# A change to a kernel

A Trainium2 kernel in raw Bass for eight cores. Each change is traced through the code before it is run; then its result is given, and at the end why.

## The inputs

From the reference program:

~~~python
D_MODEL = 1024
BATCH = 8
SEQ = 2048
DEPTH = 1
D_MIX = D_MODEL
CONV_DIM = D_MIX // 2
CONV_KSIZE = 3
SB_HEADS = 8
SB_HEAD_DIM = 64
SB_DIM = SB_HEADS * SB_HEAD_DIM
Q_BLOCK = 128
D_FF = 4 * D_MODEL
N_MOD = 6
EPS = 1e-6
IN_SPLITS = (CONV_DIM, 2 * CONV_DIM, 3 * CONV_DIM,
             3 * CONV_DIM + SB_DIM, 3 * CONV_DIM + 2 * SB_DIM)
D_IN = 3 * CONV_DIM + 3 * SB_DIM
def setup_inputs(seed: int = 0) -> dict:
    key = jax.random.key(seed)
    ks = jax.random.split(key, 20)
    f32 = jnp.float32
    nrm = lambda k, shape, s: jax.random.normal(k, shape, f32) * s
    return {
        "x": nrm(ks[0], (BATCH, SEQ, D_MODEL), 1.0),
        "c": nrm(ks[1], (BATCH, D_MODEL), 1.0),
        "w_ada": nrm(ks[2], (D_MODEL, N_MOD * D_MODEL), D_MODEL ** -0.5),
        "b_ada": nrm(ks[3], (N_MOD * D_MODEL,), 0.01),
        "norm1_g": 1.0 + nrm(ks[4], (D_MODEL,), 0.02),
        "w_in": nrm(ks[5], (D_MODEL, D_IN), D_MODEL ** -0.5),
        "conv_w": nrm(ks[6], (CONV_KSIZE, CONV_DIM), CONV_KSIZE ** -0.5),
        "q_norm_g": 1.0 + nrm(ks[7], (SB_HEAD_DIM,), 0.02),
        "k_norm_g": 1.0 + nrm(ks[8], (SB_HEAD_DIM,), 0.02),
        "conv_out_g": 1.0 + nrm(ks[9], (CONV_DIM,), 0.02),
        "attn_out_g": 1.0 + nrm(ks[10], (SB_DIM,), 0.02),
        "w_out": nrm(ks[11], (D_MIX, D_MODEL), D_MIX ** -0.5),
        "norm2_g": 1.0 + nrm(ks[12], (D_MODEL,), 0.02),
        "w_ff1": nrm(ks[13], (D_MODEL, D_FF), D_MODEL ** -0.5),
        "w_ff2": nrm(ks[14], (D_FF, D_MODEL), D_FF ** -0.5),
    }
~~~

## The kernel

This version passes the check below. Parts that the changes do not touch are left out, as marked.

~~~python
import numpy as np
import ml_dtypes
import concourse.bass as bass
import concourse.mybir as mybir
from contextlib import ExitStack
from concourse.bass_utils import run_bass_kernel_spmd
F32 = mybir.dt.float32
BF16 = mybir.dt.bfloat16
AF = mybir.ActivationFunctionType
ALU = mybir.AluOpType
S = 2048
D = 1024
DIN = 3072
DFF = 4096
NTT = 4
EPS = 1e-6
KB = 1024
NV = 96
V_C, V_BADA, V_G1, V_G2, V_CONV, V_GQ, V_GK, V_GMIX = 0, 8, 56, 64, 72, 84, 85, 86
C_ID, C_TRI, C_COMP, C_BLK, C_ONES, C_NEGM = 0, 128, 256, 384, 512, 640
SM_MODT = 0
SM_A1, SM_S1, SM_A2, SM_S2 = 48, 56, 64, 72
SM_SC32 = 80
SM_SS1, SM_RS1, SM_SS2, SM_RS2 = 88, 104, 120, 136
SM_SSM, SM_RSM = 152, 184
SM_HALO = 216
SM_C64, SM_EPS = 250, 251
UNITS = []
# ... lines 29 to 32 left out
NU = len(UNITS)
COMPS = [sum(1 for u in UNITS[:n] if u[2] > 0) for n in range(NU + 1)]
def qlo_of(n):
    i, c, kb = UNITS[n]
    return max(0, kb - 4 * i) * 128
FSTEPS = [(0, 0), (1, 0), (2, 0), (3, 0)] + [(q, t) for q in (3, 0, 1, 2) for t in (1, 2, 3)]
COST = {"T": 1.2, "Q": 4, "QB": 1.5, "V": 4, "C": 4, "SC": 1, "SA": 1, "A": 8, "B": 4, "O": 4, "N": 1.2, "F1": 4, "F2": 4, "W": 5, "NS": 2, "NN": 2}
GROUPS = ("T", "Q", "QB", "V", "C", "SC", "SA", "A", "B", "O", "N", "F1", "F2")
RATES = (9.8, 9.6, 9.2, 9.0)
PB_PRE = (0, 1, 2, 3, 4, 5, 6, 7)
PB_MID = (5, 6, 7)
def conv_tasks(t):
    return [("C", t, j, p, h) for j in range(4) for p in range(3) for h in range(2)]
def qv_tasks(t):
    out = []
    for m in range(4):
        out += [("Q", t, m, 0), ("Q", t, m, 1), ("V", t, m, 0), ("V", t, m, 1), ("Q", t, 4 + m, 0), ("Q", t, 4 + m, 1)]
    return out
def norm1_tasks(t):
    return [("X", t, 0), ("X", t, 1)] + [("T", t, kc) for kc in range(8)]
def mix(a, b):
    a = [a[i:i + 2] for i in range(0, len(a), 2)]
    b = [b[i:i + 2] for i in range(0, len(b), 2)]
    pos = [((i + 0.5) / len(a), 0, x) for i, x in enumerate(a)] + [((i + 0.5) / len(b), 1, x) for i, x in enumerate(b)]
    pos.sort(key=lambda e: e[:2])
    return [x for e in pos for x in e[2]]
def out_tasks(t):
    return [("O", t, tbi, fh, p) for tbi in range(4) for fh in range(2) for p in range(2)]
def norm2_tasks(t):
    return [("NN", t, b) for b in range(4)] + [("N", t, kc) for kc in range(8)]
def f1_tasks(s):
    return [("F1", s, ffc, h) for ffc in range(8) for h in range(2)]
def f2_tasks(s):
    return [("F2", s, tbi, fh, h) for tbi in range(4) for fh in range(2) for h in range(2)]
def follow(task):
    k = task[0]
    if k == "X":
        return [(("XR",) + task[1:], 2 if task[1] > 1 else 1), (("XN",) + task[1:], 3 if task[1] > 1 else 2)]
    if k == "Q" and task[3] == 1:
        return [(("QB",) + task[1:3], 1)]
    if k == "C" and task[3:] == (2, 1):
        return [(("SC",) + task[1:3], 2)]
    if k == "O" and task[3:] == (1, 1):
        out = [(("NS",) + task[1:3], 2)]
        if task[2] == 3:
            out += [(("NR", task[1]), 3)]
        return out
    return []
def needs(task):
    k, t = task[0], task[1] if len(task) > 1 else 0
    if k == "X":
        if t > 1 and task[2]:
            return [(("XN", t, 0), 1)]
        return [(("T", t - 1, 7), 1)] if t else []
    if k == "T":
        out = [(("XN", t, 1), 1)]
        if t == 0:
            out += [(("A", 1 if task[2] < 4 else 3), 0)]
        if t >= 2:
            out += [(("C", t - 2, 3, 2, 1), 0)]
        return out
    if k in ("Q", "V"):
        return [(("T", t, 7), 1)]
    if k == "C":
        return [(("T", t, 7), 1)]
    if k == "A":
        return [(("XN", 0, 1), 0)] + ([(("T", 0, 3), 0)] if t >= 2 else [])
    if k == "AF":
        return [(("B", 9, 1), 1)]
    if k == "W":
        return [(("B", 5, 1), 1), (("QB", 3, 7), 1), (("V", 3, 3, 1), 1), (("XN", 3, 1), 2)] + ([(("W", t - 2), 2)] if t >= 2 else [])
    if k == "B":
        return ([(("B", t - 1, task[2]), 4)] if t > 4 else []) + ([(("W", 7), 4)] if t == 10 else [])
    if k == "RS":
        return [(("SC", t, 3), 1), (("SA", t, 3), 1)]
    if k == "O":
        return [(("RS", t), 1), (("W", 7), 1)]
    if k == "NN":
        return [(("NR", t), 1)] + ([(("N", t - 1, 7), 1)] if t else [(("NN", 0, task[2] - 1), 1)] if task[2] else [])
    if k == "N":
        out = [(("NN", t, 3), 1), (("AF",), 1)]
        if t == 3:
            out += [(("O", 3, 3, 1, 1), 1)]
        return out
    if k == "F1":
        return [(("N", FSTEPS[t][1], 7), 1)] + ([(("C", 3, 3, 2, 1), 6)] if t == 0 else [])
    if k == "F2":
        return [(("F1", t, 7, 1), 2), (("B", 11, 1), 1)]
    return []
def plan():
    sched, placed, later = [], {}, {}
    def place(task, step):
        sched[step].append(task)
        assert task not in placed
        placed[task] = step
        for f, lag in follow(task):
            later.setdefault(step + lag, []).append(f)
    def ready(task, step):
        return all(p in placed and placed[p] + lag <= step for p, lag in needs(task))
    def run(queue, step, quota, mid=False):
        while len(sched) <= step:
            sched.append([])
        used = 0.0
        late = later.pop(step, [])
        for task in [x for x in late if x[0] not in ("QB", "SC", "SA")]:
            place(task, step)
        late = [x for x in late if x[0] in ("QB", "SC", "SA")]
        used += sum(COST[x[0]] for x in late)
        i = 0
        blocked = set()
        while i < len(queue) and used < quota:
            task = queue[i]
            k = task[0]
            opened = sum(1 for x in placed if x[0] == "Q" and x[3] == 0 and ("QB",) + x[1:3] not in placed)
            wait = k == "Q" and task[3] == 0 and opened > (0 if mid else 2)
            if ready(task, step) and not wait and k not in blocked and not (k in ("F1", "F2") and blocked & {"F1", "F2"}):
                place(queue.pop(i), step)
                used += COST.get(k, 0)
                if k in ("Q", "V", "C", "F1", "F2") and task[-1] == 0:
                    queue.insert(0, queue.pop(i))
                    i = 0
                    blocked.clear()
                if k in ("Q", "V", "C", "F1", "F2") and task[-1] == 1:
                    while late:
                        place(late.pop(0), step)
                continue
            blocked.add(k)
            i += 1
            if len(blocked) > 3:
                break
        while late:
            place(late.pop(0), step)
        sched[step].sort(key=lambda e: e[0] in ("X", "XR", "XN", "W", "NN"))
        return used
# ... lines 167 to 174 left out
    first = step
    c0, c1, c2, c3 = conv_tasks(0), conv_tasks(1), conv_tasks(2), conv_tasks(3)
    trans = lambda t: [("T", t, kc) for kc in range(8)]
    q = mix(qv_tasks(1), c0[:6]) + c0[6:] + trans(2) + mix(qv_tasks(2), c1[:10]) + c1[10:] + trans(3) + mix(qv_tasks(3), c2)
    q += mix([("W", kc) for kc in range(8)], c3) + [("RS", 0)] + out_tasks(0) + [("B", ci, h) for ci in (10, 11) for h in range(2)] + norm2_tasks(0)
    xq = [("X", t, p) for t in (2, 3) for p in (0, 1)]
    rs = [("RS", 1), ("RS", 2)]
    bs = [("B", ci, h) for ci in range(4, 10) for h in range(2)] + [("AF",)]
    for s in range(4):
        q += f1_tasks(s) + f2_tasks(s)
    sa = {}
    credit = 0
    for n, (i, c, kb) in enumerate(UNITS):
        if kb == 0:
            sa[first + n + 6] = ("SA", i, c)
    for n in range(NU + 6):
        s = first + n
        w = (512 - qlo_of(n)) / 512 if n < NU else 0.5
        if s in sa:
            later.setdefault(s, []).append(sa[s])
        credit = min(credit + RATES[UNITS[min(n, NU - 1)][0]] * (0.35 + w) / 1.2, 14)
        if xq and ready(xq[0], s):
            q.insert(0, xq.pop(0))
        if rs and ready(rs[0], s):
            q.insert(0, rs.pop(0))
        if bs and n >= 6 and ready(bs[0], s):
            q.insert(0, bs.pop(0))
        credit -= run(q, s, credit, True)
    step = first + NU + 6
    mid_end = step
    q += rs + [("RS", 3)]
# ... lines 206 to 218 left out
    for n, (i, c, kb) in enumerate(UNITS):
# ... lines 220 to 222 left out
    return sched, first, mid_end, placed
SCHED, FIRST, MID_END, PLACED = plan()
NSTEP = len(SCHED)
def on_act(task):
    k = task[0]
    if k == "T":
        return task[1] == 0 and task[2] < 4
    if k == "N":
        return task[1] > 0 and task[2] % 2 == 0
    if k == "F1":
        return task[1] >= 4
    return k == "QB"
def count():
    fill, aev, vev, bank, free = {}, {}, {}, {}, {}
# ... lines 237 to 239 left out
    held = {}
    tick = 0
    for step in range(NSTEP):
        for task in SCHED[step]:
# ... lines 244 to 247 left out
            if g not in bank:
                if step < FIRST:
                    cand = [b for b in PB_PRE if b not in held]
                elif step < MID_END:
                    cand = [b for b in PB_MID if b not in held]
# ... lines 253 to 274 left out
    for step in range(NSTEP + 1):
        for task in (SCHED[step - 1] if step else []):
# ... lines 277 to 295 left out
            if k == "X" and task[1] > 0 or k == "XN":
                nv += 2
# ... lines 298 to 310 left out
            if k == "C":
                nv += (1, 6, 2)[task[3]]
# ... lines 313 to 320 left out
FILL, AEV, VEV, BANK, FREE = count()
LASTP = max(FILL[g] for g in FILL if PLACED.get(g, PLACED.get(g + (1,), 0)) < FIRST)
def build(nc):
    di = lambda n, s, d: nc.dram_tensor(n, s, d, kind="ExternalInput").ap()
# ... lines 325 to 330 left out
    wout_d = di("w_out", [D, D], F32)
    wff1_d = di("w_ff1", [D, DFF], F32)
    wff2_d = di("w_ff2", [DFF, D], F32)
    out_d = nc.dram_tensor("out", [S, D], F32, kind="ExternalOutput").ap()
    es = ExitStack()
    sb = lambda n, s, d: es.enter_context(nc.sbuf_tensor(n, s, d))
    sem = lambda n: es.enter_context(nc.semaphore(n))
    AR = sb("arena", [128, 202 * KB // 2], BF16)
# ... lines 339 to 343 left out
    PS = [es.enter_context(nc.psum_tensor("ps%d" % i, [128, 1024], F32)) for i in range(4)]
    def bank(b):
        return PS[b // 2][:, (b % 2) * 512:(b % 2) * 512 + 512]
    def bank_bf(b):
        return PS[b // 2][:, (b % 2) * 512:(b % 2) * 512 + 256].bitcast(BF16)
    def pair(k):
        return PS[k][:].rearrange("p (a b) -> p a b", b=512)
    def view(off, shape, dt):
        n = 1
        for d_ in shape[1:]:
            n *= d_
        a = AR[:, off // 2:(off + n * (4 if dt == F32 else 2)) // 2]
        if dt == F32:
            a = a.bitcast(F32)
        if len(shape) == 3:
            a = a.rearrange("p (a b) -> p a b", b=shape[2])
        return a
    sm = lambda o, n=1: small[:, o:o + n]
    ident = cbf[:, C_ID:C_ID + 128]
    TRI = cbf[:, C_TRI:C_TRI + 128]
    COMP = cbf[:, C_COMP:C_COMP + 128]
    BLK = cbf[:, C_BLK:C_BLK + 128]
    ONES = cbf[:, C_ONES:C_ONES + 128]
    NEGM = cbf[:, C_NEGM:C_NEGM + 128]
# ... lines 368 to 385 left out
    acc = view(186 * KB, [128, 512], F32)
    ysq = view(188 * KB, [128, 512], BF16)
    cu = view(189 * KB, [128, 2 + 512], F32)
# ... lines 389 to 393 left out
    wo32 = xs
    gate2_b = g1b
    RING_OFF = [120, 128, 136, 152, 40, 48, 56, 64]
# ... lines 397 to 406 left out
    def x1(t, tbi):
        return x1_0[tbi // 2][:, tbi % 2, :] if t == 0 else x1_t[t][:, tbi, :]
    ZP, BP, OB = pair(0), pair(1), 4
# ... lines 410 to 412 left out
    ld_xs = [sem("ld_xs_%d" % i) for i in range(2)]
    ld_wa0 = [sem("ld_wa0_%d" % i) for i in range(2)]
    ld_wq, ld_wk, ld_wv, ld_wcon = [sem(n) for n in ("ld_wq", "ld_wk", "ld_wv", "ld_wcon")]
    ld_wo = [sem("ld_wo%d" % i) for i in range(2)]
    ld_x1 = [sem("ld_x1_%d" % i) for i in range(4)]
    ld_ring = [sem("ld_ring%d" % i) for i in range(8)]
    a_sc, v_scb, v_const, v_mod1 = [sem(n) for n in ("a_sc", "v_scb", "v_const", "v_mod1")]
    p_fill, a_ev, v_ev = [sem(n) for n in ("p_fill", "a_ev", "v_ev")]
# ... lines 421 to 424 left out
    QBS = sorted((g for g in FILL if g[0] == "QB"), key=lambda g: FILL[g])
    QIDX = {g[1:]: n for n, g in enumerate(QBS)}
    SAS = sorted((g for g in FILL if g[0] == "SA"), key=lambda g: FILL[g])
    SCS = sorted((g for g in FILL if g[0] == "SC"), key=lambda g: FILL[g])
# ... lines 429 to 431 left out
    def ring_of(s):
        if s < 4:
            return 0, s + 1
        return {3: (0, 4), 0: (4, 1), 1: (0, 5), 2: (4, 2)}[FSTEPS[s][0]]
    @block.sync
    def _(sp):
        sp.dma_start(out=vecs[:], in_=vecs_d).then_inc(ld_vecs, 16)
        sp.dma_start(out=cbf[:], in_=cbf_d).then_inc(ld_cbf, 16)
# ... lines 440 to 443 left out
        for b in range(4):
            if b == 2:
                sp.wait_ge(ld_wq, 16)
            sp.dma_start(out=xs0[b], in_=x_d[512 + b * 128:512 + (b + 1) * 128, :]).then_inc(ld_xs0[b], 16)
        sp.wait_ge(ld_wv, 16)
        for tb in range(8, 16):
            if tb >= 10:
                sp.wait_ge(v_ev, VEV[("XN", (tb - 2) // 4, (tb - 2) % 4 // 2)])
            sp.dma_start(out=xs[tb % 2], in_=x_d[tb * 128:(tb + 1) * 128, :]).then_inc(ld_xs[tb % 2], 16)
            if tb == 9:
                sp.dma_start(out=g1b, in_=bada_d[2 * D:3 * D].partition_broadcast(128)).then_inc(ld_g1b, 16)
        sp.wait_ge(v_ev, VEV[("XN", 3, 1)])
        for kc in range(2):
            sp.dma_start(out=wo32[kc], in_=wout_d[kc * 128:(kc + 1) * 128, :]).then_inc(ld_wo[kc], 16)
        sp.wait_ge(p_fill, max(last_of(("Q", "V"), (3,)), last_of(("C",), (2,))))
        for b in range(2):
            sp.dma_start(out=x1_0[b], in_=x_d[b * 256:(b + 1) * 256, :].rearrange("(b p) n -> p b n", p=128)).then_inc(ld_x1[0], 16)
        for kc in range(2, 8):
            sp.wait_ge(v_ev, VEV[("W", kc - 2)])
            sp.dma_start(out=wo32[kc % 2], in_=wout_d[kc * 128:(kc + 1) * 128, :]).then_inc(ld_wo[kc % 2], 16)
        sp.wait_ge(v_ev, VEV[("W", 7)])
        sp.dma_start(out=gate2_b, in_=bada_d[5 * D:6 * D].partition_broadcast(128)).then_inc(ld_g2b, 16)
        for t in range(1, 4):
            if t == 1:
# ... lines 468 to 479 left out
    def _(pool):
        def ada_load(ci, h):
            pool.dma_start(out=wa[h], in_=wada_d[512 * h:512 * h + 512, ci * 512:(ci + 1) * 512].rearrange("(kc p) n -> p kc n", p=128)).then_inc(ld_wa[h], 16)
        def w1_load(q, h, slot):
            pool.dma_start(out=ring[slot], in_=wff1_d[512 * h:512 * h + 512, q * 1024:(q + 1) * 1024].rearrange("(kc p) n -> p kc n", p=128)).then_inc(ld_ring[slot], 16)
        def w2_load(q, h, slot):
            pool.dma_start(out=ring[slot], in_=wff2_d[q * 1024 + 512 * h:q * 1024 + 512 * h + 512, :].rearrange("(kc p) n -> p kc n", p=128)).then_inc(ld_ring[slot], 16)
# ... lines 487 to 492 left out
        for ci in range(4, 11):
            for h in range(2):
                pool.wait_ge(p_fill, FILL[("B", ci - 1, h)] if ci > 4 else FILL[("A", 1)])
                ada_load(ci, h)
        pool.wait_ge(p_fill, last_of(("C",), (3,)))
        w1_load(0, 0, 0)
        w1_load(0, 1, 1)
        for h in range(2):
            pool.wait_ge(p_fill, FILL[("B", 10, h)])
            ada_load(11, h)
        w2_load(0, 0, 2)
        w2_load(0, 1, 3)
        for q in range(1, 4):
            pool.wait_ge(p_fill, FILL[("F1", q - 1, 7)])
            w1_load(q, 0, 0)
            w1_load(q, 1, 1)
# ... lines 509 to 516 left out
        for q, s, base in ((1, 6, 0), (2, 9, 4)):
# ... lines 518 to 524 left out
    def _(pe):
        def bank_free(g):
            p = FREE[g]
            if p is None:
                return
            if p[0] == "QB" or p[0] in ("T", "N", "F1") and on_act(p):
                pe.wait_ge(a_ev, AEV[p])
            elif p[0] == "Q":
                pe.wait_ge(v_ev, VEV[("QB",) + p[1:]])
            else:
                after = {"F2": 1, "F1": 1}.get(p[0], 0)
                if p[0] == "C":
                    after = (0, 4, 1)[p[3]]
                pe.wait_ge(v_ev, VEV[p] - after)
        def h_ready(t):
            pe.wait_ge(v_ev, VEV[("T", t, 7)])
            if t == 0:
                pe.wait_ge(a_ev, AEV[("T", 0, 3)])
        def fill(task):
            k = task[0]
            if k == "T":
                t, kc = task[1:]
                if kc == 0:
                    pe.wait_ge(v_ev, VEV[("XN", t, 1)])
# ... lines 549 to 668 left out
            if k == "F2":
# ... lines 670 to 672 left out
                if h == 0:
                    bank_free(g)
                    if (tbi, fh) == (0, 0):
                        pe.wait_ge(ld_ring[base + 2], 16 * loads)
                        pe.wait_ge(ld_ring[base + 3], 16 * loads)
                        pe.wait_ge(v_ev, VEV[("F1", s, 7)])
# ... lines 679 to 742 left out
    def _(act):
        def part(task):
            k = task[0]
            if k == "X" and task[1] == 0:
                e = AEV[task]
                for b in range(2 * task[2], 2 * task[2] + 2):
                    act.wait_ge(ld_xs0[b], 16)
                    act.activation(out=xn[:, b, :], in_=xs0[b], func=AF.Square, accum_out=sm(SM_SS1 + b), scale=float(D) ** -0.5).then_inc(a_ev, 1)
            if k == "XR":
                t, p = task[1:]
                e, col = AEV[task], 4 * t + 2 * p
                if t == 0:
                    act.wait_ge(a_ev, AEV[("X", t, p)])
                else:
                    act.wait_ge(v_ev, VEV[("X", t, p)])
                act.activation(out=sm(SM_SS1 + col, 2), in_=sm(SM_SS1 + col, 2), func=AF.Ln, bias=sm(SM_EPS)).then_inc(a_ev, 1)
                act.wait_ge(a_ev, e - 1)
                act.activation(out=sm(SM_RS1 + col, 2), in_=sm(SM_SS1 + col, 2), func=AF.Exp, scale=-0.5).then_inc(a_ev, 1)
# ... lines 761 to 793 left out
            if k == "NS" and task[1]:
# ... lines 795 to 797 left out
                if t > 1:
                    act.wait_ge(a_ev, AEV[("NS", t - 1, tbi)])
                act.activation(out=junk2[:, tbi, :], in_=x1(t, tbi), func=AF.Square, accum_out=sm(SM_SS2 + 4 * t + tbi), scale=float(D) ** -0.5).then_inc(a_ev, 1)
            if k == "NR":
                t = task[1]
                e = AEV[task]
                if t:
                    act.wait_ge(a_ev, max(AEV[("NS", t, b)] for b in range(4)))
                else:
                    act.wait_ge(v_ev, VEV[("NS", t, 3)])
                act.activation(out=sm(SM_SS2 + 4 * t, 4), in_=sm(SM_SS2 + 4 * t, 4), func=AF.Ln, bias=sm(SM_EPS)).then_inc(a_ev, 1)
                act.wait_ge(a_ev, e - 1)
                act.activation(out=sm(SM_RS2 + 4 * t, 4), in_=sm(SM_SS2 + 4 * t, 4), func=AF.Exp, scale=-0.5).then_inc(a_ev, 1)
# ... lines 811 to 855 left out
    def _(dve):
        cw = lambda j, k: vecs[:, V_CONV + 3 * j + k:V_CONV + 3 * j + k + 1]
        def part(task):
            k = task[0]
            if k == "X" and task[1]:
                t, p = task[1:]
                dve.wait_ge(p_fill, FILL[("T", t - 1, 7)])
                for b in range(2 * p, 2 * p + 2):
                    if t == 1:
                        dve.wait_ge(ld_xs0[b], 32)
                    else:
                        dve.wait_ge(ld_xs[b % 2], 16 * (2 * (t - 2) + p + 1))
                    xb = xs0[b] if t == 1 else xs[b % 2]
                    dve.scalar_tensor_tensor(out=xn[:, b, :], in0=xb, scalar=1.0 / D, in1=xb, op0=ALU.mult, op1=ALU.mult, accum_out=sm(SM_SS1 + 4 * t + b)).then_inc(v_ev, 1)
            if k == "XN":
                t, p = task[1:]
                dve.wait_ge(a_ev, AEV[("XR", t, p)])
                for b in range(2 * p, 2 * p + 2):
                    dve.tensor_scalar_mul(out=xn[:, b, :], in0=xs[b % 2] if t > 1 else xs0[b], scalar1=sm(SM_RS1 + 4 * t + b)).then_inc(v_ev, 1)
            if k == "T" and not on_act(task):
                t, kc = task[1:]
# ... lines 877 to 887 left out
                dve.scalar_tensor_tensor(out=dst, in0=bank(BANK[("Q", t, it)]), scalar=vecs[:, V_GQ + f:V_GQ + f + 1], in1=rin[QIDX[(t, it)] % 2], op0=ALU.mult, op1=ALU.mult).then_inc(v_ev, 1)
# ... lines 889 to 892 left out
            if k == "C" and task[4] == 1:
# ... lines 894 to 899 left out
                if p == 1:
# ... lines 901 to 905 left out
                    dve.wait_ge(v_ev, VEV[("C", t, j, 0)])
                    dve.tensor_tensor(out=cu[:, 2:514], in0=b, in1=csb, op=ALU.mult).then_inc(v_ev, 1)
                    dve.wait_ge(v_ev, e - 4)
                    dve.tensor_scalar_mul(out=acc, in0=cu[:, 2:514], scalar1=cw(j, 2)).then_inc(v_ev, 1)
                    dve.wait_ge(v_ev, e - 3)
                    dve.scalar_tensor_tensor(out=acc, in0=cu[:, 1:513], scalar=cw(j, 1), in1=acc, op0=ALU.mult, op1=ALU.add).then_inc(v_ev, 1)
                    dve.wait_ge(v_ev, e - 2)
                    dve.scalar_tensor_tensor(out=acc, in0=cu[:, 0:512], scalar=cw(j, 0), in1=acc, op0=ALU.mult, op1=ALU.add).then_inc(v_ev, 1)
                    dve.tensor_copy(sm(SM_HALO + 2 * j, 2), cu[:, 512:514]).then_inc(v_ev, 1)
                if p == 2:
                    ydst = yc[:, j, t * 512:(t + 1) * 512]
                    dve.wait_ge(p_fill, FILL[g])
                    dve.wait_ge(v_ev, VEV[("C", t, j, 1)])
                    dve.tensor_tensor(out=ydst, in0=b, in1=acc, op=ALU.mult).then_inc(v_ev, 1)
                    dve.wait_ge(v_ev, e - 1)
                    n = SCS.index(("SC", t, j))
                    if n:
                        dve.wait_ge(p_fill, FILL[SCS[n - 1]])
                    dve.tensor_tensor(out=ysq, in0=ydst, in1=ydst, op=ALU.mult).then_inc(v_ev, 1)
            if k in ("SC", "SA"):
                t, j = task[1:]
# ... lines 927 to 981 left out
            if k == "NS" and task[1] == 0:
                t, tbi = task[1:]
                dve.wait_ge(v_ev, VEV[("O", t, tbi, 1, 1)])
                dve.scalar_tensor_tensor(out=xn2[:, tbi, :], in0=x1(t, tbi), scalar=1.0 / D, in1=x1(t, tbi), op0=ALU.mult, op1=ALU.mult, accum_out=sm(SM_SS2 + 4 * t + tbi)).then_inc(v_ev, 1)
            if k == "NN":
                t, tbi = task[1:]
                dve.wait_ge(a_ev, AEV[("NR", t)])
                if t:
                    dve.wait_ge(p_fill, FILL[("N", t - 1, 7)])
                dve.tensor_scalar_mul(out=xn2[:, tbi, :], in0=x1(t, tbi), scalar1=sm(SM_RS2 + 4 * t + tbi)).then_inc(v_ev, 1)
            if k == "N" and not on_act(task):
                t, kc = task[1:]
# ... lines 994 to 1034 left out
        for kc in range(8):
# ... lines 1036 to 1058 left out
def prep_inputs(inputs):
# ... lines 1060 to 1081 left out
    col = lambda v, n: np.asarray(v, np.float32).reshape(n, 128).T
    in_maps = []
    for b in range(x.shape[0]):
# ... lines 1085 to 1090 left out
        vecs[:, V_GQ] = np.tile(f(inputs["q_norm_g"]), 2)
        vecs[:, V_GK] = np.tile(f(inputs["k_norm_g"]), 2)
# ... lines 1093 to 1098 left out
_CACHE = {}
def kernel(**inputs):
    in_maps = prep_inputs(inputs)
    if "nc" not in _CACHE:
        nc = bass.Bass("TRN2", target_bir_lowering=False)
        build(nc)
        _CACHE["nc"] = nc
    nc = _CACHE["nc"]
    res = run_bass_kernel_spmd(nc, in_maps, core_ids=list(range(8)))
    out = np.stack([np.asarray(r["out"], dtype=np.float32) for r in res.results], axis=0)
    return out
~~~

## The check

Each version is built for the chip and then run in the instruction-level simulator with its race detector on. The run must end, and the outputs must be finite and agree with the reference within bounds. A version can fail by a data race, a semaphore race, a deadlock, NaN or inf, wrong values, a read of memory that it has not written, or a refusal by the build. The simulator fills memory that was never written with NaN and refuses most reads of bytes that still belong to an earlier tile. The race detector takes semaphore waits and drains, with what follows from them, as order. Queue order serves between TensorE's matmuls and transposes, except in the row-tile case below; on another engine it does not order a compute instruction's write after an earlier compute instruction's read, whatever the distance. It also counts as data races, when nothing orders them, two engines on one PSUM bank and 32-partition quadrant, reads included; two matmuls from different row tiles of one tiling mode into one bank and quadrant; and two Pool instructions in which different Q7 cores both read or both write the same 16 partitions, the cores being counted from each operand's start partition. A wait on an engine's compute instruction covers its earlier compute instructions. Most reads of SBUF or PSUM bytes last written under another tensor's name are refused, padding included.

## Change 1, to the kernel above

~~~diff
--- before.py
+++ after.py
@@ -38,16 +38,23 @@
 FSTEPS = [(0, 0), (1, 0), (2, 0), (3, 0)] + [(q, t) for q in (3, 0, 1, 2) for t in (1, 2, 3)]
 COST = {"T": 1.2, "Q": 4, "QB": 1.5, "V": 4, "C": 4, "SC": 1, "SA": 1, "A": 8, "B": 4, "O": 4, "N": 1.2, "F1": 4, "F2": 4, "W": 5, "NS": 2, "NN": 2}
 GROUPS = ("T", "Q", "QB", "V", "C", "SC", "SA", "A", "B", "O", "N", "F1", "F2")
-RATES = (9.8, 9.6, 9.2, 9.0)
+PE_US = {"T": 0.45, "Q": 0.86, "QB": 0.3, "V": 0.86, "C": 0.86, "SC": 0.65, "SA": 0.65, "B": 0.9, "O": 0.86, "N": 0.45, "F1": 0.86, "F2": 0.86}
+ACT_US = {"Q": 0.6, "QB": 1.25, "XR": 0.5, "RS": 0.5, "NR": 0.5}
+DVE_US = {"T": 0.5, "QB": 0.75, "V": 0.7, "SC": 0.16, "SA": 0.16, "B": 0.3, "O": 0.75, "N": 0.5, "F1": 1.4, "F2": 1.4, "X": 1.25, "XN": 0.7,
+          "W": 1.25, "CA": 1.25, "CB": 0.9, "NS": 1.25, "NN": 0.75, "AF": 0.3}
+C_US = (0.7, 0.85, 1.15)
+BANK_US = {"F1": 0.7, "F2": 0.7, "C": 0.7}
+LUMPS = ("X", "XR", "XN", "W", "CA", "CB", "NS", "NN")
+HOP = 0.12
+PACE = 2.2
 PB_PRE = (0, 1, 2, 3, 4, 5, 6, 7)
 PB_MID = (5, 6, 7)
 def conv_tasks(t):
     return [("C", t, j, p, h) for j in range(4) for p in range(3) for h in range(2)]
-def qv_tasks(t):
-    out = []
-    for m in range(4):
-        out += [("Q", t, m, 0), ("Q", t, m, 1), ("V", t, m, 0), ("V", t, m, 1), ("Q", t, 4 + m, 0), ("Q", t, 4 + m, 1)]
-    return out
+def qv_first(t):
+    return [("Q", t, m, h) for m in (0, 4) for h in range(2)] + [("V", t, m, h) for m in (3, 2, 1, 0) for h in range(2)]
+def qv_rest(t):
+    return [("Q", t, m, h) for m in (1, 5, 2, 6, 3, 7) for h in range(2)]
 def norm1_tasks(t):
     return [("X", t, 0), ("X", t, 1)] + [("T", t, kc) for kc in range(8)]
 def mix(a, b):
@@ -64,28 +71,32 @@
     return [("F1", s, ffc, h) for ffc in range(8) for h in range(2)]
 def f2_tasks(s):
     return [("F2", s, tbi, fh, h) for tbi in range(4) for fh in range(2) for h in range(2)]
+def blocks(t, p):
+    return range(2 * p, 2 * p + 2) if t < 2 else range(p, p + 1)
 def follow(task):
     k = task[0]
     if k == "X":
-        return [(("XR",) + task[1:], 2 if task[1] > 1 else 1), (("XN",) + task[1:], 3 if task[1] > 1 else 2)]
+        return [(("XR",) + task[1:], 1), (("XN",) + task[1:], 2)]
     if k == "Q" and task[3] == 1:
         return [(("QB",) + task[1:3], 1)]
+    if k == "C" and task[3:] == (1, 1):
+        return [(("CA",) + task[1:3], 1), (("CB",) + task[1:3], 2)]
     if k == "C" and task[3:] == (2, 1):
         return [(("SC",) + task[1:3], 2)]
     if k == "O" and task[3:] == (1, 1):
         out = [(("NS",) + task[1:3], 2)]
-        if task[2] == 3:
-            out += [(("NR", task[1]), 3)]
+        if task[2] % 2:
+            out += [(("NR", task[1], task[2] // 2), 3)]
         return out
     return []
 def needs(task):
     k, t = task[0], task[1] if len(task) > 1 else 0
     if k == "X":
         if t > 1 and task[2]:
-            return [(("XN", t, 0), 1)]
+            return [(("X", t, task[2] - 1), 1)] + ([(("XN", t, task[2] - 2), 4)] if task[2] > 1 else [])
         return [(("T", t - 1, 7), 1)] if t else []
     if k == "T":
-        out = [(("XN", t, 1), 1)]
+        out = [(("XN", t, 1 if t < 2 else 3), 1)]
         if t == 0:
             out += [(("A", 1 if task[2] < 4 else 3), 0)]
         if t >= 2:
@@ -94,13 +105,13 @@
     if k in ("Q", "V"):
         return [(("T", t, 7), 1)]
     if k == "C":
-        return [(("T", t, 7), 1)]
+        return [(("T", t, 7), 1)] + ([(("CB", t, task[2]), task[4])] if task[3] == 2 else [])
     if k == "A":
         return [(("XN", 0, 1), 0)] + ([(("T", 0, 3), 0)] if t >= 2 else [])
     if k == "AF":
         return [(("B", 9, 1), 1)]
     if k == "W":
-        return [(("B", 5, 1), 1), (("QB", 3, 7), 1), (("V", 3, 3, 1), 1), (("XN", 3, 1), 2)] + ([(("W", t - 2), 2)] if t >= 2 else [])
+        return [(("B", 5, 1), 1), (("QB", 3, 7), 1), (("V", 3, 3, 1), 1), (("XN", 3, 3), 2)] + ([(("W", t - 2), 2)] if t >= 2 else [])
     if k == "B":
         return ([(("B", t - 1, task[2]), 4)] if t > 4 else []) + ([(("W", 7), 4)] if t == 10 else [])
     if k == "RS":
@@ -108,7 +119,7 @@
     if k == "O":
         return [(("RS", t), 1), (("W", 7), 1)]
     if k == "NN":
-        return [(("NR", t), 1)] + ([(("N", t - 1, 7), 1)] if t else [(("NN", 0, task[2] - 1), 1)] if task[2] else [])
+        return [(("NR", t, task[2] // 2), 1)] + ([(("N", t - 1, 7), 1)] if t else [])
     if k == "N":
         out = [(("NN", t, 3), 1), (("AF",), 1)]
         if t == 3:
@@ -117,7 +128,7 @@
     if k == "F1":
         return [(("N", FSTEPS[t][1], 7), 1)] + ([(("C", 3, 3, 2, 1), 6)] if t == 0 else [])
     if k == "F2":
-        return [(("F1", t, 7, 1), 2), (("B", 11, 1), 1)]
+        return [(("F1", t, 7, 1), 0), (("B", 11, 1), 1)]
     return []
 def plan():
     sched, placed, later = [], {}, {}
@@ -175,34 +186,167 @@
     first = step
     c0, c1, c2, c3 = conv_tasks(0), conv_tasks(1), conv_tasks(2), conv_tasks(3)
     trans = lambda t: [("T", t, kc) for kc in range(8)]
-    q = mix(qv_tasks(1), c0[:6]) + c0[6:] + trans(2) + mix(qv_tasks(2), c1[:10]) + c1[10:] + trans(3) + mix(qv_tasks(3), c2)
-    q += mix([("W", kc) for kc in range(8)], c3) + [("RS", 0)] + out_tasks(0) + [("B", ci, h) for ci in (10, 11) for h in range(2)] + norm2_tasks(0)
-    xq = [("X", t, p) for t in (2, 3) for p in (0, 1)]
+    q = qv_first(1) + mix(qv_rest(1), c0) + trans(2) + qv_first(2) + mix(qv_rest(2), c1) + trans(3) + qv_first(3) + mix(qv_rest(3), c2[:12])
+    ws = [("W", kc) for kc in range(8)]
+    q += c2[12:] + c3 + [("RS", 0)] + out_tasks(0) + [("B", ci, h) for ci in (10, 11) for h in range(2)] + norm2_tasks(0)
+    xq = [("X", t, b) for t in (2, 3) for b in range(4)]
     rs = [("RS", 1), ("RS", 2)]
     bs = [("B", ci, h) for ci in range(4, 10) for h in range(2)] + [("AF",)]
     for s in range(4):
         q += f1_tasks(s) + f2_tasks(s)
-    sa = {}
-    credit = 0
-    for n, (i, c, kb) in enumerate(UNITS):
-        if kb == 0:
-            sa[first + n + 6] = ("SA", i, c)
+    pe = act = dve = 0.0
+    u_t, sp_t, r_t, b_t, a_t, o_t, z_t, ya_t = {}, {}, {}, {}, {}, {}, {}, {}
+    done, sq_t, end = {}, {}, {}
+    for task in placed:
+        done[task] = 0.0
+    bank_t, bank_of, group_of = {b: 0.0 for b in PB_MID}, {}, lambda e: e[:-1] if e[0] in ("Q", "V", "C", "F1", "F2") else e
+    urgent = []
+    paid, owed = 0.0, 0.0
+    dve_us = lambda e: 0.0 if e[0] in ("Q", "V", "C", "F1", "F2") and e[-1] == 0 else C_US[e[3]] if e[0] == "C" else DVE_US.get(e[0], 0.0)
+    width = lambda m: (512 - qlo_of(m)) / 512 if 0 <= m < NU else 0.0
+    act_unit = lambda m: 0.2 + 0.83 * width(m) if 0 <= m < NU else 0.0
+    a_unit = lambda m: 0.16 + 1.06 * width(m) if 0 <= m < NU else 0.0
+    def inputs(task):
+        k, t, z = task[0], task[1] if len(task) > 1 else 0, task[-1] if len(task) > 1 else 0
+        if k == "Q" and task[3] == 0 and any(x[0] == "Q" and ("QB",) + x[1:3] not in placed for x in placed if x[0] == "Q" and x[3] == 0):
+            return None
+        src = {"QB": [("Q", t) + task[2:] + (1,)], "SC": [("C",) + task[1:] + (2, 1)], "XR": [("X",) + task[1:]], "XN": [("XR",) + task[1:]],
+               "T": [("XN", t, 1 if t < 2 else 3)], "F2": [("F1", t, 7 if z else 3, 1)],
+               "N": [("NN", t, 3)], "NN": [("NR", t, z // 2)], "NR": [("NS", t, 2 * z + b) for b in range(2)], "NS": [("O",) + task[1:] + (1, 1)],
+               "O": [("RS", t), ("W", 7)], "RS": [("SC", t, 3), ("SA", t, 3)]}.get(k, [])
+        src = src + [("T", t, 7)] if k in ("Q", "V", "C") else src
+        if k == "CB" and ("CA",) + task[1:] not in placed or k == "C" and not ready(task, s):
+            return None
+        src = src + [("N", FSTEPS[t][1], 7)] if k == "F1" else src
+        if any(x not in done for x in src):
+            return None
+        return max([0.0] + [done[x] + HOP for x in src])
     for n in range(NU + 6):
         s = first + n
-        w = (512 - qlo_of(n)) / 512 if n < NU else 0.5
-        if s in sa:
-            later.setdefault(s, []).append(sa[s])
-        credit = min(credit + RATES[UNITS[min(n, NU - 1)][0]] * (0.35 + w) / 1.2, 14)
+        while len(sched) <= s:
+            sched.append([])
+        before = sched[s - 1] if n else []
+        m = n - 3
+        if 0 <= m < NU and UNITS[m][2] > 0:
+            pe = max(pe, r_t[m] + HOP) + 0.43 * width(m) + 0.03
+        m = n - 2
+        if 0 <= m < NU:
+            pe = max(pe, sp_t[m] + HOP) + 0.43 * width(m) + 0.03
+            b_t[m] = pe
+        m = n - 1
+        if 0 <= m < NU:
+            act = max(act, z_t[m] + HOP, a_t.get(m - 3, 0.0) + HOP) + act_unit(m)
+            u_t[m] = act
+        for task in before:
+            if task[0] in ACT_US and not (task[0] == "Q" and task[3] == 0):
+                src = {"QB": end.get(task), "Q": end.get(task)}.get(task[0]) or inputs(task) or 0.0
+                act = max(act, src + HOP) + ACT_US[task[0]]
+                if task[0] == "QB":
+                    bank_t[bank_of[task]] = act - 0.5 + HOP
+                done[task] = act
+        m = n - 2
+        if 0 <= m < NU:
+            act = max(act, b_t[m] + HOP, a_t.get(m - 1, 0.0) + HOP) + act_unit(m)
+            r_t[m] = act
+        m = n - 1
+        if 0 <= m < NU:
+            act += act_unit(m)
+            sp_t[m] = act
+        m = n - 4
+        if 0 <= m < NU:
+            pe = max(pe, a_t[m] + HOP) + 0.22 * width(m) + 0.12
+            o_t[m] = pe
+        m = n - 3
+        if 0 <= m < NU:
+            dve = max(dve, r_t[m] + HOP, o_t.get(m - 2, 0.0)) + a_unit(m)
+            a_t[m] = dve
+        for task in before:
+            us = dve_us(task)
+            if us:
+                dve = max(dve, end.get(task, 0.0) + HOP if task[0] != "QB" else done[task] + HOP, 0.0 if task in end else inputs(task) or 0.0) + us
+                g = group_of(task)
+                b = bank_of.get(("Q",) + task[1:] if task[0] == "QB" else g)
+                if b is not None:
+                    bank_t[b] = dve - us + BANK_US.get(task[0], us) + HOP
+                done[task] = dve
+            elif task not in done and not (task[0] in ("Q", "V", "C", "F1", "F2") and task[-1] == 0):
+                done[task] = end.get(task, pe)
+        m = n - 4
+        if 0 <= m < NU and UNITS[m][2] == 0:
+            dve = max(dve, o_t[m] + HOP) + 1.1
+            urgent.append(("SA",) + UNITS[m][:2])
+            ya_t[UNITS[m][:2]] = dve
+        if n < NU:
+            pe = max(pe, u_t.get(n - 1, 0.0) + HOP) + 0.22 * width(n) + (0.27 if UNITS[n][2] >= 4 * UNITS[n][0] else 0.1)
+            z_t[n] = pe
+        goal = max(r_t.get(n - 2, 0.0), sp_t.get(n - 1, 0.0) - 0.43 * width(n - 2))
+        owed += PACE * (0.35 + (width(n) or 0.5)) / 1.2
+        room = 3.5 - a_unit(n - 2) - max(0.0, dve - pe)
+        spare = 1.9
         if xq and ready(xq[0], s):
-            q.insert(0, xq.pop(0))
+            urgent.append(xq.pop(0))
         if rs and ready(rs[0], s):
-            q.insert(0, rs.pop(0))
-        if bs and n >= 6 and ready(bs[0], s):
-            q.insert(0, bs.pop(0))
-        credit -= run(q, s, credit, True)
+            urgent.append(rs.pop(0))
+        if ws and not any(e[0] == "W" for e in urgent) and ready(ws[0], s):
+            urgent.insert(0, ws.pop(0))
+        if bs and n >= 6 and not any(e[0] == "B" for e in urgent) and ready(bs[0], s):
+            urgent.insert(0, bs.pop(0))
+        while True:
+            pick = None
+            seen = set()
+            for task in urgent + q:
+                k = task[0]
+                if k in seen or k in ("F1", "F2") and seen & {"F1", "F2"}:
+                    continue
+                if len(seen - {e[0] for e in urgent}) > 3:
+                    break
+                at = inputs(task) if task in urgent or ready(task, s) else None
+                if k == "SA":
+                    at = ya_t[task[1:]] + HOP if n >= 2 else None
+                g = group_of(task)
+                if at is None or k == "AF" and not ready(task, s):
+                    seen.add(k)
+                    continue
+                if k in PE_US:
+                    b = bank_of.get(g)
+                    if b is None:
+                        b = min(bank_t, key=lambda e: (bank_t[e], e))
+                        at = max(at, bank_t[b])
+                    if at > max(pe + 0.1, goal - 0.2):
+                        seen.add(k)
+                        continue
+                if (dve_us(task) > room + 0.3 or ACT_US.get(k, 0.0) > spare) and (k not in PE_US or pe >= goal - 0.3):
+                    seen.add(k)
+                    continue
+                pick = (task, at, b if k in PE_US else None)
+                break
+            if pick is None or pe >= goal and paid >= owed and pick[0] not in urgent:
+                break
+            task, at, b = pick
+            g = group_of(task)
+            (urgent if task in urgent else q).remove(task)
+            sched[s].append(task)
+            placed[task] = s
+            urgent += [f for f, lag in follow(task)]
+            if task[0] in ("Q", "V", "C", "F1", "F2") and task[-1] == 0:
+                other = task[:-1] + (1,)
+                q.remove(other)
+                urgent.insert(0, other)
+            room -= dve_us(task)
+            spare -= ACT_US.get(task[0], 0.0) if not (task[0] == "Q" and task[3] == 0) else 0.0
+            if b is not None:
+                pe = max(pe, at) + PE_US[task[0]]
+                paid += PE_US[task[0]]
+                end[task] = pe
+                bank_of[g] = b
+                bank_t[b] = 1e9
+        if not sched[s]:
+            pe += 0.4
+        sched[s].sort(key=lambda e: e[0] in LUMPS)
+        paid = max(paid, owed - 2.5)
     step = first + NU + 6
     mid_end = step
-    q += rs + [("RS", 3)]
+    q = urgent + q + rs + [("RS", 3)]
     nn, n2 = lambda t: norm2_tasks(t)[:4], lambda t: norm2_tasks(t)[4:]
     q += out_tasks(1) + out_tasks(2) + nn(1) + out_tasks(3)[:8] + n2(1) + nn(2) + out_tasks(3)[8:] + f1_tasks(4)[:4] + n2(2) + f1_tasks(4)[4:] + nn(3)
     q += f2_tasks(4) + n2(3) + f1_tasks(5) + f2_tasks(5) + f1_tasks(6)
@@ -220,8 +364,8 @@
         assert placed[("QB", i, c)] <= first + n - 2 and placed[("QB", i, 4 + c)] <= first + n - 2, (i, c)
         if kb >= 4 * i:
             assert placed[("V", i, kb - 4 * i, 1)] <= first + n + 2, (i, kb)
-    return sched, first, mid_end, placed
-SCHED, FIRST, MID_END, PLACED = plan()
+    return sched, first, mid_end, placed, bank_of
+SCHED, FIRST, MID_END, PLACED, MID_BANK = plan()
 NSTEP = len(SCHED)
 def on_act(task):
     k = task[0]
@@ -249,7 +393,8 @@
                 if step < FIRST:
                     cand = [b for b in PB_PRE if b not in held]
                 elif step < MID_END:
-                    cand = [b for b in PB_MID if b not in held]
+                    cand = [MID_BANK[g]]
+                    assert MID_BANK[g] not in held, g
                 else:
                     cand = [b for b in range(8) if b not in held]
                 b = min(cand, key=lambda e: (lru[e], e))
@@ -294,6 +439,12 @@
                 na += 1
                 aev[g] = na
             if k == "X" and task[1] > 0 or k == "XN":
+                nv += len(blocks(task[1], task[2]))
+                vev[g] = nv
+            if k == "CA":
+                nv += 2
+                vev[g] = nv
+            if k == "CB":
                 nv += 2
                 vev[g] = nv
             if k in ("T", "N") and not on_act(task):
@@ -309,7 +460,7 @@
                 nv += 2
                 vev[g] = nv
             if k == "C":
-                nv += (1, 6, 2)[task[3]]
+                nv += (1, 2, 2)[task[3]]
                 vev[g] = nv
             if k == "F1":
                 nv += 1 if on_act(task) else 2
@@ -448,11 +599,11 @@
         sp.wait_ge(ld_wv, 16)
         for tb in range(8, 16):
             if tb >= 10:
-                sp.wait_ge(v_ev, VEV[("XN", (tb - 2) // 4, (tb - 2) % 4 // 2)])
+                sp.wait_ge(v_ev, VEV[("XN", (tb - 2) // 4, (tb - 2) % 4)])
             sp.dma_start(out=xs[tb % 2], in_=x_d[tb * 128:(tb + 1) * 128, :]).then_inc(ld_xs[tb % 2], 16)
             if tb == 9:
                 sp.dma_start(out=g1b, in_=bada_d[2 * D:3 * D].partition_broadcast(128)).then_inc(ld_g1b, 16)
-        sp.wait_ge(v_ev, VEV[("XN", 3, 1)])
+        sp.wait_ge(v_ev, VEV[("XN", 3, 3)])
         for kc in range(2):
             sp.dma_start(out=wo32[kc], in_=wout_d[kc * 128:(kc + 1) * 128, :]).then_inc(ld_wo[kc], 16)
         sp.wait_ge(p_fill, max(last_of(("Q", "V"), (3,)), last_of(("C",), (2,))))
@@ -527,14 +678,16 @@
             p = FREE[g]
             if p is None:
                 return
-            if p[0] == "QB" or p[0] in ("T", "N", "F1") and on_act(p):
+            if p[0] == "QB":
+                pe.wait_ge(a_ev, AEV[p] - 1)
+            elif p[0] in ("T", "N", "F1") and on_act(p):
                 pe.wait_ge(a_ev, AEV[p])
             elif p[0] == "Q":
                 pe.wait_ge(v_ev, VEV[("QB",) + p[1:]])
             else:
                 after = {"F2": 1, "F1": 1}.get(p[0], 0)
                 if p[0] == "C":
-                    after = (0, 4, 1)[p[3]]
+                    after = (0, 0, 1)[p[3]]
                 pe.wait_ge(v_ev, VEV[p] - after)
         def h_ready(t):
             pe.wait_ge(v_ev, VEV[("T", t, 7)])
@@ -545,7 +698,7 @@
             if k == "T":
                 t, kc = task[1:]
                 if kc == 0:
-                    pe.wait_ge(v_ev, VEV[("XN", t, 1)])
+                    pe.wait_ge(v_ev, VEV[("XN", t, 1 if t < 2 else 3)])
                 if kc == 0 and t == 0:
                     pe.wait_ge(ld_cbf, 16)
                 bank_free(task)
@@ -672,10 +825,9 @@
                 base, loads = ring_of(s)
                 if h == 0:
                     bank_free(g)
-                    if (tbi, fh) == (0, 0):
-                        pe.wait_ge(ld_ring[base + 2], 16 * loads)
-                        pe.wait_ge(ld_ring[base + 3], 16 * loads)
-                        pe.wait_ge(v_ev, VEV[("F1", s, 7)])
+                if (tbi, fh) == (0, 0):
+                    pe.wait_ge(ld_ring[base + 2 + h], 16 * loads)
+                    pe.wait_ge(v_ev, VEV[("F1", s, 7 if h else 3)])
                 for ffc in range(4 * h, 4 * h + 4):
                     last = pe.matmul(bank(BANK[g]), lhsT=gT[s % 2][:, ffc, tbi * 128:(tbi + 1) * 128], rhs=ring[base + 2 + h][:, ffc % 4, fh * 512:(fh + 1) * 512], start=ffc == 0, stop=ffc == 7)
                 if h == 1:
@@ -750,14 +902,14 @@
                     act.activation(out=xn[:, b, :], in_=xs0[b], func=AF.Square, accum_out=sm(SM_SS1 + b), scale=float(D) ** -0.5).then_inc(a_ev, 1)
             if k == "XR":
                 t, p = task[1:]
-                e, col = AEV[task], 4 * t + 2 * p
+                e, col, w = AEV[task], 4 * t + blocks(t, p)[0], len(blocks(t, p))
                 if t == 0:
                     act.wait_ge(a_ev, AEV[("X", t, p)])
                 else:
                     act.wait_ge(v_ev, VEV[("X", t, p)])
-                act.activation(out=sm(SM_SS1 + col, 2), in_=sm(SM_SS1 + col, 2), func=AF.Ln, bias=sm(SM_EPS)).then_inc(a_ev, 1)
+                act.activation(out=sm(SM_SS1 + col, w), in_=sm(SM_SS1 + col, w), func=AF.Ln, bias=sm(SM_EPS)).then_inc(a_ev, 1)
                 act.wait_ge(a_ev, e - 1)
-                act.activation(out=sm(SM_RS1 + col, 2), in_=sm(SM_SS1 + col, 2), func=AF.Exp, scale=-0.5).then_inc(a_ev, 1)
+                act.activation(out=sm(SM_RS1 + col, w), in_=sm(SM_SS1 + col, w), func=AF.Exp, scale=-0.5).then_inc(a_ev, 1)
             if k == "T" and on_act(task):
                 t, kc = task[1:]
                 if kc == 0:
@@ -799,15 +951,16 @@
                     act.wait_ge(a_ev, AEV[("NS", t - 1, tbi)])
                 act.activation(out=junk2[:, tbi, :], in_=x1(t, tbi), func=AF.Square, accum_out=sm(SM_SS2 + 4 * t + tbi), scale=float(D) ** -0.5).then_inc(a_ev, 1)
             if k == "NR":
-                t = task[1]
-                e = AEV[task]
-                if t:
-                    act.wait_ge(a_ev, max(AEV[("NS", t, b)] for b in range(4)))
-                else:
-                    act.wait_ge(v_ev, VEV[("NS", t, 3)])
-                act.activation(out=sm(SM_SS2 + 4 * t, 4), in_=sm(SM_SS2 + 4 * t, 4), func=AF.Ln, bias=sm(SM_EPS)).then_inc(a_ev, 1)
+                t, p = task[1:]
+                e, col = AEV[task], 4 * t + 2 * p
+                for tbi in range(2 * p, 2 * p + 2):
+                    if t:
+                        act.wait_ge(a_ev, AEV[("NS", t, tbi)])
+                    else:
+                        act.wait_ge(v_ev, VEV[("NS", t, tbi)])
+                act.activation(out=sm(SM_SS2 + col, 2), in_=sm(SM_SS2 + col, 2), func=AF.Ln, bias=sm(SM_EPS)).then_inc(a_ev, 1)
                 act.wait_ge(a_ev, e - 1)
-                act.activation(out=sm(SM_RS2 + 4 * t, 4), in_=sm(SM_SS2 + 4 * t, 4), func=AF.Exp, scale=-0.5).then_inc(a_ev, 1)
+                act.activation(out=sm(SM_RS2 + col, 2), in_=sm(SM_SS2 + col, 2), func=AF.Exp, scale=-0.5).then_inc(a_ev, 1)
             if k == "N" and on_act(task):
                 t, kc = task[1:]
                 act.wait_ge(p_fill, FILL[task])
@@ -860,17 +1013,17 @@
             if k == "X" and task[1]:
                 t, p = task[1:]
                 dve.wait_ge(p_fill, FILL[("T", t - 1, 7)])
-                for b in range(2 * p, 2 * p + 2):
+                for b in blocks(t, p):
                     if t == 1:
                         dve.wait_ge(ld_xs0[b], 32)
                     else:
-                        dve.wait_ge(ld_xs[b % 2], 16 * (2 * (t - 2) + p + 1))
+                        dve.wait_ge(ld_xs[b % 2], 16 * (2 * (t - 2) + b // 2 + 1))
                     xb = xs0[b] if t == 1 else xs[b % 2]
                     dve.scalar_tensor_tensor(out=xn[:, b, :], in0=xb, scalar=1.0 / D, in1=xb, op0=ALU.mult, op1=ALU.mult, accum_out=sm(SM_SS1 + 4 * t + b)).then_inc(v_ev, 1)
             if k == "XN":
                 t, p = task[1:]
                 dve.wait_ge(a_ev, AEV[("XR", t, p)])
-                for b in range(2 * p, 2 * p + 2):
+                for b in blocks(t, p):
                     dve.tensor_scalar_mul(out=xn[:, b, :], in0=xs[b % 2] if t > 1 else xs0[b], scalar1=sm(SM_RS1 + 4 * t + b)).then_inc(v_ev, 1)
             if k == "T" and not on_act(task):
                 t, kc = task[1:]
@@ -905,23 +1058,27 @@
                     dve.wait_ge(p_fill, FILL[g])
                     dve.wait_ge(v_ev, VEV[("C", t, j, 0)])
                     dve.tensor_tensor(out=cu[:, 2:514], in0=b, in1=csb, op=ALU.mult).then_inc(v_ev, 1)
-                    dve.wait_ge(v_ev, e - 4)
-                    dve.tensor_scalar_mul(out=acc, in0=cu[:, 2:514], scalar1=cw(j, 2)).then_inc(v_ev, 1)
-                    dve.wait_ge(v_ev, e - 3)
-                    dve.scalar_tensor_tensor(out=acc, in0=cu[:, 1:513], scalar=cw(j, 1), in1=acc, op0=ALU.mult, op1=ALU.add).then_inc(v_ev, 1)
-                    dve.wait_ge(v_ev, e - 2)
-                    dve.scalar_tensor_tensor(out=acc, in0=cu[:, 0:512], scalar=cw(j, 0), in1=acc, op0=ALU.mult, op1=ALU.add).then_inc(v_ev, 1)
-                    dve.tensor_copy(sm(SM_HALO + 2 * j, 2), cu[:, 512:514]).then_inc(v_ev, 1)
                 if p == 2:
                     ydst = yc[:, j, t * 512:(t + 1) * 512]
                     dve.wait_ge(p_fill, FILL[g])
-                    dve.wait_ge(v_ev, VEV[("C", t, j, 1)])
+                    dve.wait_ge(v_ev, VEV[("CB", t, j)])
                     dve.tensor_tensor(out=ydst, in0=b, in1=acc, op=ALU.mult).then_inc(v_ev, 1)
                     dve.wait_ge(v_ev, e - 1)
                     n = SCS.index(("SC", t, j))
                     if n:
                         dve.wait_ge(p_fill, FILL[SCS[n - 1]])
                     dve.tensor_tensor(out=ysq, in0=ydst, in1=ydst, op=ALU.mult).then_inc(v_ev, 1)
+            if k == "CA":
+                t, j = task[1:]
+                dve.wait_ge(v_ev, VEV[("C", t, j, 1)])
+                dve.tensor_scalar_mul(out=acc, in0=cu[:, 2:514], scalar1=cw(j, 2)).then_inc(v_ev, 1)
+                dve.wait_ge(v_ev, VEV[task] - 1)
+                dve.scalar_tensor_tensor(out=acc, in0=cu[:, 1:513], scalar=cw(j, 1), in1=acc, op0=ALU.mult, op1=ALU.add).then_inc(v_ev, 1)
+            if k == "CB":
+                t, j = task[1:]
+                dve.wait_ge(v_ev, VEV[("CA", t, j)])
+                dve.scalar_tensor_tensor(out=acc, in0=cu[:, 0:512], scalar=cw(j, 0), in1=acc, op0=ALU.mult, op1=ALU.add).then_inc(v_ev, 1)
+                dve.tensor_copy(sm(SM_HALO + 2 * j, 2), cu[:, 512:514]).then_inc(v_ev, 1)
             if k in ("SC", "SA"):
                 t, j = task[1:]
                 col = sm(SM_SSM + 8 * t + (4 if k == "SA" else 0), 4)
@@ -985,7 +1142,7 @@
                 dve.scalar_tensor_tensor(out=xn2[:, tbi, :], in0=x1(t, tbi), scalar=1.0 / D, in1=x1(t, tbi), op0=ALU.mult, op1=ALU.mult, accum_out=sm(SM_SS2 + 4 * t + tbi)).then_inc(v_ev, 1)
             if k == "NN":
                 t, tbi = task[1:]
-                dve.wait_ge(a_ev, AEV[("NR", t)])
+                dve.wait_ge(a_ev, AEV[("NR", t, tbi // 2)])
                 if t:
                     dve.wait_ge(p_fill, FILL[("N", t - 1, 7)])
                 dve.tensor_scalar_mul(out=xn2[:, tbi, :], in0=x1(t, tbi), scalar1=sm(SM_RS2 + 4 * t + tbi)).then_inc(v_ev, 1)
~~~

### Trace

1. Hunks in order.
- Cost tables replace `RATES`; `qv_tasks` becomes `qv_first`/`qv_rest`, with V blocks in order 3, 2, 1, 0.
- `blocks`, `follow`, `needs`: X/XR/XN take one block each for t ≥ 2; CA and CB split from C p=1; NR split in two; F2 lag becomes 0.
- The mid planner is rewritten as a time model. W leaves `q` for its own list `ws`.
- `MID_BANK` fixes the PSUM banks 5, 6, 7.
- `count`: v_ev totals for X, XN, CA, CB, C.
- sync: XN indices of the `xs` loads.
- PE: `bank_free` offsets, T wait, F2 waits.
- ACT: XR widths, NR halves.
- DVE: X and XN loops, C p=1 split, CA/CB parts, NN wait.

2. Cost tables and picker in general. A task is emitted by PE in its step, and `count` walks `SCHED[step - 1]` for the evacuations, so DVE runs the part of a step-s task in iteration s+1. Lumps (X, XR, XN, W, CA, CB, NS, NN) sort to the end of their step. The sort is stable.

3. X/XN for t = 2, 3. Is the two-slot ring `xs` counted right? X(2,0): `16 * (2 * 0 + 0 + 1)` = 16 on slot 0. X(2,2): 16·2 = 32 on slot 0, load tb=10, issued after `VEV[("XN", 2, 0)]`. X(3,3): 16·(2+1+1) = 64 on slot 1, load tb=15 after XN(3,1). `needs` places XN(t, b-2) four steps before X(t, b), so DVE reaches that XN first. `nv += len(blocks(...))` gives 1 for t ≥ 2 and 2 for t = 1, matching the loops.

4. XR. Width 1 or 2 from column 4t + blocks[0]. Its X event is awaited, and XN waits for XR's Exp. T now waits for XN(t,3), the last of the four. Columns agree.

5. C, CA, CB. Old p=1 counted 6; the printed tail had five increments, leaving one for the partly unseen head. New p=1 counts 2: that one and the `cu` product. CA increments 2 and CB 2, as in `count`. The first CA instruction waits for the product, the second for `VEV[task] - 1`, CB for CA, and p=2 for CB.
Can the next group's product overwrite `cu` while CB reads it? C groups keep queue order because a blocked kind enters `seen`. p=2, h=1 comes at least one step after CB, and its DVE wait on `VEV[("CB", t, j)]` covers earlier DVE work. The next p=1 and CA follow it. `acc` is rewritten by CA(j+1) after a wait on C(j+1,1), which also covers the p=2 read of `acc`. No overlap remains.

6. `bank_free` for C: offsets (0, 0, 1). For p=1 the PSUM read is the last of the two increments, so 0 is right; for p=2 the read is one before `ysq`. The QB offset `AEV[p] - 1` depends on ACT lines left out; it fits an evacuation whose first of two operations reads the bank, and is not decided here.

7. `MID_BANK` assertion. The planner marks a bank 1e9 while held and releases it when the next step processes the reader, Q's bank at QB. `count`'s release lines are left out; nothing printed contradicts them.

8. NR and NN. NR(t,p) touches columns 4t+2p and the next, after both NS events. NN(t,tbi) waits for `NR(t, tbi // 2)`, so for t=0 the NS write of `xn2[:, tbi]` is finished through ACT's wait. For t>0 the `N(t-1,7)` fill wait stays. Closed.

9. F2. For (tbi, fh) = (0, 0), h=0 waits for ring base+2 and F1 number 3; h=1 for base+3 and F1 number 7. The matmuls with h=0 read ffc 0..3, with h=1 4..7. Later tiles follow on PE, which has waited. Matches.

10. W. The sync queue reads:
`for kc in range(2): ... wo32[kc]`, then `sp.wait_ge(p_fill, max(last_of(("Q", "V"), (3,)), last_of(("C",), (2,))))`, then the `x1_0` loads, then kc = 2..7, each after `VEV[("W", kc - 2)]`.
So the third w_out block is not loaded until PE has filled the last C of t = 2. The W part is left out, but `VEV[("W", ...)]` and `DVE_US["W"]` put it on DVE, and W(2) must consume the block loaded into `wo32[0]`, so it has to wait for that load.
Question: can W(2) stand on DVE ahead of work that PE needs before C(2,3,2,1)?
Before the change the queue had all of `c2` before `mix([("W", kc) ...], c3)`. C was ready after T, so W came behind `c2`.

11. After it, `ws` is separate and inserted at the head of `urgent` as soon as `ready`: B(5,1), QB(3,7), V(3,3,1), XN(3,3), and W(kc-2) two steps earlier. None names C(2, ...). The queue holds `mix(qv_rest(3), c2[:12])` and only then `c2[12:] + c3`. So about six C groups (j = 2, 3) are still unplaced when QB(3,7) is placed, at step s0. W(0) can go at s0+1, W(1) at s0+2, W(2) at s0+3.

12. How fast can the six groups go? PACE allows about 2.2·1.35/1.2 = 2.5 µs of PE fill per full-width step, and a C group costs 1.72; six cost 10.3 µs, more than four steps, SC aside. On DVE one j costs 0.7 + 0.85 + 1.15 + 1.25 + 0.9 = 4.85 µs. `room` starts near 3.5 − 1.22 = 2.28, and W takes 1.25 of it first. That puts C(2,3,2,1) about s0+6 to s0+8. An early run of C is limited: each p=2 waits a step for CB, and Q takes its alternate turns in the mix.

13. Effect. DVE in iteration s0+4 stops at W(2) until the kc=2 load. SP waits for p_fill of C(2,3,2,1). PE needs DVE on the way: apart from those up to step s0+3, the evacuations that free banks 5, 6, 7 are behind W(2), and in the planner's model the output matmul of unit n−4 follows `a_t` of DVE iteration n−1, so about iteration s0+6 it needs a DVE product queued after W(2). DVE is in order, so that work cannot pass W(2). The cycle is DVE → SP → PE → DVE. It is avoided only if the last C of t=2 is placed within about two steps of W(2), which the rates above do not suggest.

14. Remaining places. V order 3..0 means V(3,3,1) is no longer the last V, but QB(3,7), queued later, normally follows all V. SA now follows its unit by model time; its wait lines are left out. `run` after mid places CA at lag 1 and CB at lag 2.

15. Weighing. Conv split, rings and counts agree. The remaining fault is the freed W order against an unchanged SP wait on `last_of(("C",), (2,))`. The exact step numbers come from an estimate and the W part is unseen, so some chance of a pass stays. The forecast is a deadlock.

Verdict before the run: it deadlocks (chance of passing: 36 in 100).

### Result

The version deadlocked.

~~~text
DeadlockException: Deadlock detected!
simulate(): machine quiescent with 5 timeline(s) still parked — deadlock:
  Core 0: PE waits for ACT, ACT waits for DVE, DVE waits for SP, SP waits for PE.
  Core 0: PE is stuck at I-2916 (EventSemaphore, just before kernel.py:859): a_r (Sem144) is 82 and must be >= 83. ACT I-8285 (Activation, kernel.py:999) would add 1, but comes 1 instruction after I-8284, where ACT is stuck; 77 more instructions would add to it.
  Core 0: ACT is stuck at I-8284 (EventSemaphore, just before kernel.py:999): v_a (Sem146) is 81 and must be >= 82. DVE I-10304 (TensorTensor, kernel.py:1201) would add 1, but comes 4 instructions after I-10300, where DVE is stuck; 78 more instructions would add to it.
  Core 0: DVE is stuck at I-10300 (EventSemaphore, just before kernel.py:1128): ld_wo0 (Sem119) is 16 and must be >= 32. SP I-82 (DMACopy, kernel.py:614) would add 16, but comes 4 instructions after I-78, where SP is stuck; 2 more instructions would add to it.
  Core 0: SP is stuck at I-78 (EventSemaphore, just before kernel.py:611): p_fill (Sem137) is 180 and must be >= 188. PE I-2977 (Matmult, kernel.py:763) would add 1, but comes 61 instructions after I-2916, where PE is stuck; 383 more instructions would add to it.
  Core 0: PL is stuck at I-171 (EventSemaphore, just before kernel.py:635): p_fill (Sem137) is 180 and must be >= 209. PE I-2977 (Matmult, kernel.py:763) would add 1, but comes 61 instructions after I-2916, where PE is stuck; 383 more instructions would add to it.
~~~

## Trying a fix

Steps 10 to 13 found this cycle. DVE is stuck on `ld_wo0` at 16 of 32, the `kc=2` load of W(2); SP sits before it at `p_fill` 180 of 188; PE and ACT then wait behind DVE. Supplying planner order suffices: W(2) after both SP conditions.

~~~diff
--- before.py
+++ after.py
@@ -112,7 +112,7 @@
         return [(("B", 9, 1), 1)]
     if k == "W":
-        return [(("B", 5, 1), 1), (("QB", 3, 7), 1), (("V", 3, 3, 1), 1), (("XN", 3, 3), 2)] + ([(("W", t - 2), 2)] if t >= 2 else [])
+        return [(("B", 5, 1), 1), (("QB", 3, 7), 1), (("V", 3, 0, 1), 1), (("XN", 3, 3), 2)] + ([(("W", t - 2), 2), (("C", 2, 3, 2, 1), 1)] if t >= 2 else [])
     if k == "B":
-        return ([(("B", t - 1, task[2]), 4)] if t > 4 else []) + ([(("W", 7), 4)] if t == 10 else [])
+        return ([(("B", t - 1, task[2]), 4)] if t > 4 else []) + ([(("W", 7), 4)] if t == 10 else []) + ([(("C", 3, 3, 2, 1), 1)] if t == 11 else [])
     if k == "RS":
         return [(("SC", t, 3), 1), (("SA", t, 3), 1)]
~~~

W(2) now follows the last C of t=2 and V(3,0,1), now the last V, so SP can pass its wait. B(11) likewise follows the last C of t=3, for which Pool waits before `ada_load(11, h)`. Later W tasks could outlast the middle phase, where `ws` would be lost, but PE stopped with 78 `a_r` increments left. Faults in left-out wait lines, hidden until now, remain the main risk. Chance of passing: 66 in 100.

The patched version passed the check.

The pass confirms the planner order as a cure on the check; the patched version was not run on a chip. W(2) to W(7) give up running before the last C of t = 2, a part of the freedom `ws` gave. Neither the `V(3,0,1)` need nor that of B(11) was tested alone. Another place to mend is `q = urgent + q + rs + [("RS", 3)]`, which would lose W left in `ws`.

## Why change 1 failed

Rule, from the sync queue: the kc=2 load of `w_out` is issued behind one `p_fill` wait, for the later of the last Q or V of t = 3 and the last C of t = 2, so no W past W(1) may precede work that PE needs to reach that fill. Before the change, W stood behind all of `c2` in `q`. A chip would hang too: these are plain semaphore waits, and the Trainium skill's PSUM page calls the ScalarE and VectorE queues strict FIFO.

The trace in hindsight. The forecast was right, by the right cause. Steps 10 and 11 decided it. One false detail is in step 13: "The cycle is DVE → SP → PE → DVE". The message has four parties, with ACT between PE and DVE: PE stopped on `a_r`, not directly on a DVE product. Step 12 also reads PACE as a limit on PE fill, which it is not: the loop stops on `pe >= goal and paid >= owed`, so fill can go on past the owed amount while `pe` is below `goal`. The arithmetic of step 12 recounts correctly (2.475, 10.32, 4.85, 2.28), but its step placement was an estimate, and W's wait was inferred from a left-out part. The message confirms that wait and that W(2) came before the fill SP waits for; it does not give the step numbers, nor which side of the `max` in SP's wait is the 188. That it is the last C of t = 2 rests on the queue order, since the patch changed the V need as well. On step 7, the kernel built, so the `MID_BANK` assertion held. The patched version keeps step 6's QB offset, so the check accepts it.

To carry over. When a scheduler change lets a task run earlier, read the in-order DMA queue that feeds it: a load standing behind a wait on unrelated later work, where that work in turn needs something queued behind the task, needs that work ordered ahead of the task, by a prerequisite or by the queue order as before the change, or has to be issued where it does not stand behind that wait.
